# A change to a kernel

A Trainium2 kernel in raw Bass. Each change is traced through the code before it is run; then its result is given, and at the end why.

## The inputs

From the reference program:

~~~python
D_MODEL = 1024
BATCH = 1
SEQ = 256
DEPTH = 2
N_MIXERS = 2
N_A_LAYERS = (DEPTH + 1) // 2
N_B_LAYERS = DEPTH // 2
CHUNK = 128
GATE_WIDTH = D_MODEL
GATE_GROUPS = 8
GATE_GROUP_DIM = GATE_WIDTH // GATE_GROUPS
WINDOW_DILATIONS = ((128, 1), (512, 4), (2048, 16))
N_DIL_GROUPS = len(WINDOW_DILATIONS)
ATT_HEADS = 8
HEAD_DIM = 64
ATT_WIDTH = ATT_HEADS * HEAD_DIM
N_BUCKETS = 32
MAX_EXACT = N_BUCKETS // 2
REL_MAX_DISTANCE = max(w for w, _ in WINDOW_DILATIONS)
D_FF = 4 * D_MODEL
EPS = 1e-6
NEG_INF = -1e30
CHUNK_2 = 64
POOL_WINDOWS = (2, 4, 8, 16)
N_POOL_GROUPS = len(POOL_WINDOWS)
POOL_GROUP_DIM = D_MODEL // N_POOL_GROUPS
CONV_WIDTH = 3
D_FF_2 = ((8 * D_MODEL // 3 + 255) // 256) * 256
N_SUB = 3
N_MOD = 3
RMS_EPS = 1e-6
N_POOL_LAYERS = (DEPTH + 1) // 2
N_CONV_LAYERS = DEPTH // 2
_drawn_inputs = setup_inputs
def setup_inputs(seed=0):
    out = dict(first_inputs(seed))
    for name, value in second_inputs(seed + 1).items():
        if name != "x":
            out[name + "_2"] = value
    return out
def setup_inputs(seed=0):
    import zlib
    import numpy as np
    out = dict(_drawn_inputs(seed))
    spreads = {}
    factors = {'a_ln_b': 4.474}
    for name, (base, spread) in spreads.items():
        noise = np.random.default_rng([zlib.crc32(name.encode()), seed]).standard_normal(out[name].shape)
        drawn = base * np.exp(spread * noise) if base else spread * noise
        out[name] = __import__('jax').numpy.asarray(drawn.astype(out[name].dtype))
    for name, factor in factors.items():
        out[name] = (out[name] * factor).astype(out[name].dtype)
    return out
~~~

## The kernel

This version passes the check below. Parts that the changes do not touch are left out, as marked.

~~~python
from contextlib import ExitStack
import math
import numpy as np
import concourse.bass as bass
from concourse import mybir
ALU = mybir.AluOpType
ACT = mybir.ActivationFunctionType
AX_X = mybir.AxisListType.X
F32 = mybir.dt.float32
F32R = mybir.dt.float32r
P = 128
D = 1024
KT = D // P
TOKENS = 256
TT = TOKENS // P
SLAB = 2048
UPK = 4
UPN = SLAB // UPK
DOWNK = SLAB // D
RING = 5
LEAD = 3
FILL = 4
NORM_FILLS = TT * KT // FILL
EPS = 1e-6
D_FF = 4 * D
D_FF_2 = ((8 * D // 3 + 255) // 256) * 256
HALF = UPN // 2
COLS = D // 2
MLP_CHUNKS = D_FF // UPN
FFN_CHUNKS = D_FF_2 // HALF
HEADS = 8
# ... lines 32 to 37 stand in the diff
GROUPS = 8
ADA_COLS = 9 * D
ADA_UNITS = ADA_COLS // UPN
POOL_WINDOWS = (2, 4, 8, 16)
POOLS = len(POOL_WINDOWS)
CONV_W = 3
ROWS = {}
for _name, _n in (("mix", 2 * KT), ("mlp", 2 * KT), ("norm", 6 * KT), ("convw", CONV_W * KT), ("bs", GROUPS), ("c", KT)):
    ROWS[_name] = (sum(n for _, n in ROWS.values()), _n)
N_ROWS = sum(n for _, n in ROWS.values())
ADA_AT = {"mlp0": 0, "qkv": MLP_CHUNKS, "mlp1": MLP_CHUNKS + 2, "ffn0": ADA_UNITS, "ffn1": ADA_UNITS + FFN_CHUNKS - 2}
MODS = {"mlp1": (0,), "ffn0": (1, 2), "ffn1": (3,), "ffn2": (4, 5)}
MOD_FILLS = 2 * KT // FILL
# ... lines 51 to 58 stand in the diff
    longest = max(w for w, _ in WINDOWS)
    for g, (window, dil) in enumerate(WINDOWS):
        for i in range(VLEN):
            d = TOKENS - 1 - i
            if d < 0 or d % dil or d // dil > window // dil:
                m[N_BUCKETS, g, i] = NEG_INF * HD ** 0.5
# ... lines 65 to 67 left out
            m[b, g, i] = HD ** 0.5
    return m
def pool_weights():
    full = np.zeros((len(POOL_WINDOWS), TOKENS, TOKENS), np.float64)
# ... lines 72 to 75 left out
    both = np.concatenate([full[:, :P, :], full[:, P:, P:]], axis=2)
    return np.ascontiguousarray(both.transpose(1, 0, 2).astype(np.float32))
class Phase:
    def __init__(self, slab, up, tr, split, norm):
        self.slab, self.up, self.tr, self.split, self.norm = slab, up, tr, split, norm
def mid_fill(p, name, c):
    return p.tr + NORM_FILLS + TT * c + (MOD_FILLS * len(MODS.get(name, ())) if c else 0)
def plan():
    def fused(name, slabs, chunks):
        fills = NORM_FILLS + TT * chunks + MOD_FILLS * len(MODS.get(name, ()))
        return name, slabs * chunks, chunks, fills, TT * chunks, 1
    parts = [
        ("setup", 0, 0, 3, 0, 0),
        ("gate_in", 8, 4, NORM_FILLS, 0, 1),
        ("positions", 0, 0, GROUPS, 0, 0),
# ... lines 91 to 98 stand in the diff
        ("pool", 1, 0, POOLS, 0, 1),
        fused("ffn1", 3, FFN_CHUNKS),
        fused("ffn2", 3, FFN_CHUNKS),
        ("conv_in", 12, 6, NORM_FILLS, 0, 1),
        ("conv_out", 4, 0, 2 * KT, 0, 0),
# ... lines 104 to 106 left out
    at, c = {}, [0, 0, 0, 0, 0]
    for name, *n in parts:
        at[name] = Phase(*c)
# ... lines 110 to 112 left out
def build(nc, x, mix_norm_g, mlp_norm_g, final_norm_g, a_w_in, a_ln_g, a_ln_b, a_w_s, a_b_s, a_w_out,
# ... lines 114 to 116 left out
    at = plan()
    N_SLABS = at["end"].slab
    ctx = ExitStack()
    with ctx:
        def sb(name, shape, dt=F32):
            return ctx.enter_context(nc.sbuf_tensor(name, shape, dt))
        def sem(name):
            return ctx.enter_context(nc.semaphore(name))
        raw_at = -(-nc.sbuf_base // 32) * 32
        raw = sb("raw", [P, RING, SLAB])
        w_lo = nc.alloc_sbuf_tensor_at("w_lo", [P, RING, SLAB], F32R, offset=raw_at)
        w_hi = sb("w_hi", [P, RING, SLAB], F32R)
        ada_raw = sb("ada_raw", [P, 2, SLAB])
        ada_acc = sb("ada_acc", [P, ADA_COLS])
        res = sb("res", [P, TT, D])
# ... lines 132 to 145 stand in the diff
        vecT = sb("vecT", [P, N_ROWS])
        adabT = sb("adabT", [P, 2, 72])
        cond = sb("cond", [P, KT])
        sumsq = sb("sumsq", [P, TT, 2])
        msq = sb("msq", [P, TT])
# ... lines 151 to 155 left out
        den = sb("den", [P, 2 * HEADS])
        rden = sb("rden", [P, 2 * HEADS])
        nmx = sb("nmx", [P, 2 * HEADS])
# ... lines 159 to 165 left out
        ws_raw = region[:, 6144:7168].rearrange("p (g n) -> p g n", g=GROUPS)
        ws_T = region[:, 7168:8192].rearrange("p (g n) -> p g n", g=GROUPS)
        rows = region[0:N_ROWS, 8192:8320]
        rows_b = region[0:72, 8320:8576].rearrange("p (l n) -> p l n", l=2)
        tail = ADA_COLS - NG * VLEN
# ... lines 171 to 176 stand in the diff
        gF = region[:, 4096:5120]
        pool_y = region[:, 4096:6144].rearrange("p (k n) -> p k n", k=KT)
        ps_B = region[:, 6144:7168]
        pool_w = region[:, 7168:7168 + POOLS * 3 * P].rearrange("p (w n) -> p w n", w=POOLS)
        b_tok = region[:, 3072:5120].rearrange("p (t n) -> p t n", t=TT)
        uT = region[:, 5120:5120 + KT * (TOKENS + 2)].rearrange("p (k n) -> p k n", k=KT)
        conv = region[:, 7184:7184 + KT * TOKENS].rearrange("p (k n) -> p k n", k=KT)
        up_ps = ctx.enter_context(nc.psum_tensor("up_ps", [P, TT, UPN], F32))
        acc = ctx.enter_context(nc.psum_tensor("acc", [P, TT, D], F32))
        tr_ps = ctx.enter_context(nc.psum_tensor("tr_ps", [P, 2, 512], F32))
        raw_landed = [sem(f"raw_landed{i}") for i in range(RING)]
        ada_landed = [sem(f"ada_landed{i}") for i in range(2)]
        x_landed, small_landed = sem("x_landed"), sem("small_landed")
        ln_landed, mask_landed = sem("ln_landed"), sem("mask_landed")
# ... lines 191 to 197 stand in the diff
        consts_ready, ws_masked = sem("consts_ready"), sem("ws_masked")
        up0_ready, acc_ready = sem("up0_ready"), sem("acc_ready")
        tr_ready, tr_hi, tr_read = sem("tr_ready"), sem("tr_hi"), sem("tr_read")
        y_half, xT_ready = sem("y_half"), sem("xT_ready")
        res_ready, sumsq_ready, rstd_ready = ([sem(f"{n}{t}") for t in range(TT)]
                                              for n in ("res_ready", "sumsq_ready", "rstd_ready"))
        xn_ready = sem("xn_ready")
        msq_ready = sem("msq_ready")
        gelu_done, relu_done, mlp_mid = sem("gelu_done"), sem("relu_done"), sem("mlp_mid")
        var_ready, ln_rstd, vn_ready, mix_ready, gated = (sem("var_ready"), sem("ln_rstd"), sem("vn_ready"),
                                                          sem("mix_ready"), sem("gated"))
        cond_ready = sem("cond_ready")
# ... lines 210 to 216 stand in the diff
        pool_landed, sums_ready, pool_lo = sem("pool_landed"), sem("sums_ready"), sem("pool_lo")
        conv_copied, u_ready, conv_hi, conv_lo = sem("conv_copied"), sem("u_ready"), sem("conv_hi"), sem("conv_lo")
        conv_step = sem("conv_step")
        dve_step = sem("dve_step")
        block = ctx.enter_context(nc.Block())
        NORM = {n: at[n].norm for n in ("gate_in", "mlp0", "qkv", "mlp1", "final1", "ffn0", "pool", "ffn1", "ffn2",
                                        "conv_in", "ffn3", "final2")}
        XN = {n: i for i, n in enumerate(n for n in NORM if n != "final1")}
        XT = {n: i for i, n in enumerate(n for n in XN if n not in ("pool", "final2"))}
        SUBS = ["ffn0", "pool", "ffn1", "ffn2", "conv_in", "ffn3"]
        up_view = lambda r: r.rearrange("p (k n) -> p k n", k=UPK)
        down_view = lambda r: r.rearrange("p (k n) -> p k n", k=DOWNK)
        ffn_view = lambda r: r.rearrange("p (k h n) -> p k h n", k=UPK, h=2)
# ... lines 230 to 237 stand in the diff
            srcs = {"mix": mix_norm_g.rearrange("l (k p) -> (l k) p", p=P),
                    "mlp": mlp_norm_g.rearrange("l (k p) -> (l k) p", p=P),
                    "norm": norm_g_2.rearrange("l s (k p) -> (l s k) p", p=P),
                    "convw": conv_w_2.rearrange("j w (k p) -> (j w k) p", p=P),
                    "bs": a_b_s[0],
                    "c": c_2.rearrange("b (k p) -> (b k) p", p=P)}
            for name, (r0, n) in ROWS.items():
                sp.dma_start(rows[r0:r0 + n, :], srcs[name]).then_inc(small_landed, 16)
            sp.dma_start(rows_b, ada_b_2.rearrange("l (k p) -> k l p", p=P)).then_inc(small_landed, 16)
            sp.dma_start(ws_raw, a_w_s[0].rearrange("g t s -> t g s")).then_inc(ws_landed, 16)
            def load(g, src, view):
                slot = g % RING
                if g >= RING:
                    sp.wait_ge(slab_used, g - RING + 1)
                dst = view(raw[:, slot, :])
                for h in range(2):
                    if len(src.shape) == 4:
                        part = (slice(None), slice(None), h)
                    else:
                        k = src.shape[1] // 2
                        part = (slice(None), slice(h * k, (h + 1) * k))
                    sp.dma_start(dst[part], src[part]).then_inc(raw_landed[slot], 16)
            def down_src(w, row):
                return w[bass.ds(row, DOWNK * P), :].rearrange("(k p) n -> p k n", p=P)
# ... lines 262 to 265 left out
            for n, chunk in enumerate((2, 3, 0, 1)):
# ... lines 267 to 269 left out
                if n == 1:
                    sp.dma_start(ln_g, a_ln_g.to_broadcast([P, D])).then_inc(ln_landed, 16)
                    sp.dma_start(ln_b, a_ln_b.to_broadcast([P, D])).then_inc(ln_landed, 16)
                    sp.dma_start(rel[0:N_BUCKETS, :], rel_bias).then_inc(mask_landed, 16)
                    sp.dma_start(mask_sb, masks).then_inc(mask_landed, 16)
# ... lines 275 to 277 left out
            def mlp(name, layer):
# ... lines 279 to 282 left out
                def down(g, j):
                    for s in range(2):
                        load(g + s, down_src(w_down[layer], j * UPN + s * DOWNK * P), down_view)
# ... lines 286 to 290 left out
            sp.wait_ge(bias_sb_ready, 1)
            sp.dma_start(bias_rows.rearrange("(h n) -> h n", h=HEADS), bias_v).then_inc(bias_stored, 16)
            mlp("mlp0", 0)
            g0 = at["qkv"].slab
            for c in range(9):
                for s in range(2):
# ... lines 297 to 307 stand in the diff
            def gate_rows(layer):
                if layer:
                    sp.wait_ge(res_ready[1], 2 * NORM["ffn2"])
                for s in range(3):
                    sp.dma_start(gate_B[:, s, :], ada_b_2[layer:layer + 1, (3 * s + 2) * D:(3 * s + 3) * D]
                                 .to_broadcast([P, D])).then_inc(row_landed, 16)
            def ffn(name, idx, rows_of=None):
                g0 = at[name].slab
                layer, which = divmod(idx, 2)
# ... lines 317 to 328 left out
            sp.dma_start(pool_w, means).then_inc(pool_landed, 16)
            sp.dma_start(ps_B, pool_scale_2.to_broadcast([P, D])).then_inc(ps_landed, 16)
# ... lines 331 to 344 left out
            sp.dma_start(gF, final_g_2.rearrange("(a n) -> a n", a=1).to_broadcast([P, D])).then_inc(gF_landed, 16)
            for t in range(TT):
                for c in range(2):
                    sp.wait_ge(xn_ready, 4 * XN["final2"] + 2 * t + c + 1)
                    sp.dma_start(out[0, t * P:(t + 1) * P, c * COLS:(c + 1) * COLS], xn[:, t, c * COLS:(c + 1) * COLS])\
                        .then_inc(out_stored, 16)
            sp.wait_ge(out_stored, 32 * TT)
        @block.gpsimd
        def _(pool):
            nc.gpsimd.memset(flip[:, :, :], 0.0).then_inc(consts_ready, 1)
# ... lines 355 to 363 left out
            pool.wait_ge(ws_landed, 16)
            nc.gpsimd.affine_select(out=ws_raw, in_=ws_raw, compare_op=ALU.is_ge, fill=0.0, base=0,
                                    pattern=[[0, GROUPS], [-1, P]], channel_multiplier=1).then_inc(ws_masked, 1)
            def inverse_root(src, dst, ready):
                nc.gpsimd.tensor_tensor(dst, src, neg_half[:, 0:1], ALU.pow).then_inc(ready, 1)
            scaled = [0]
            def root_of(src, by, op, t, ready):
                nc.gpsimd.tensor_scalar(msq[:, t:t + 1], src, by, EPS, op, ALU.add).then_inc(msq_ready, 1)
# ... lines 372 to 388 left out
        def _(act):
            def split_hi(n):
                if n < N_SLABS:
                    slot = n % RING
                    act.wait_ge(raw_landed[slot], 32 * (n // RING + 1))
                    nc.scalar.activation(w_hi[:, slot, :], raw[:, slot, :], ACT.Copy).then_inc(hi_ready, 1)
            def ahead(g):
                split_hi(g + LEAD)
            def hi_part(dst, tr):
                act.wait_ge(tr_ready, tr + 1)
                src = tr_ps[:, tr % 2, 0:dst.shape[1] * P].rearrange("p (f n) -> p f n", n=P)
                nc.scalar.activation(dst, src, ACT.Copy).then_inc(tr_hi, 1)
            def squares(n, t):
                for c in range(2):
# ... lines 403 to 407 left out
                    nc.scalar.activation(xn[:, t, cols], res[:, t, cols], ACT.Square, scale=D ** -0.5,
                                         accum_out=sumsq[:, t, c:c + 1]).then_inc(sumsq_ready[t], 1)
            def norm_out(name, t, gain_of):
                for b in range(KT // FILL):
                    fill = at[name].tr + (KT // FILL) * t + b
                    act.wait_ge(tr_ready, fill + 1)
                    for q in range(FILL):
                        k = b * FILL + q
                        scale, bias = gain_of(k)
                        dst, src = xn[:, t, k * P:(k + 1) * P], tr_ps[:, fill % 2, q * P:(q + 1) * P]
# ... lines 418 to 452 left out
            c0 = ROWS["c"][0]
# ... lines 454 to 459 left out
            for c in range(4):
                ahead(g)
                dst = (g_v, g_u)[c // 2]
# ... lines 463 to 477 left out
            def mlp(name):
# ... lines 479 to 481 left out
                def hidden(c, t, g):
# ... lines 483 to 486 left out
                    nc.scalar.activation(pre[:, t, :], up_ps[:, t, :], ACT.Relu).then_inc(relu_done, 1)
                    act.wait_ge(relu_done, 2 * (m0 + c) + t + 1)
                    nc.scalar.activation(mid[:, t, :], pre[:, t, :], ACT.Square).then_inc(mlp_mid, 1)
# ... lines 490 to 520 left out
            stage = [mid, pre, xn]
            for c in range(6):
                g = p.slab + 2 * c
                ahead(g)
                for t in range(TT):
# ... lines 526 to 529 left out
                    nc.scalar.activation(stage[c % 3][:, t, 0:UPN], up_ps[:, t, :], ACT.Copy).then_inc(qkv_copied, 1)
                ahead(g + 1)
            for b in range(3):
                g = p.slab + 12 + 2 * b
                if b < 2:
                    load_ada(ADA_AT["qkv"] + b, 0)
                ahead(g)
                for t in range(TT):
# ... lines 538 to 540 left out
                        act.wait_ge(slab_used, g + 2)
                    act.wait_ge(bias_stored, 16)
                    nc.scalar.activation(v_tok[:, t, b * UPN:(b + 1) * UPN], up_ps[:, t, :], ACT.Copy)\
                        .then_inc(qkv_copied, 1)
                if b < 2:
# ... lines 546 to 577 stand in the diff
                s = sub % 3
                return lambda k: (gain[:, s, k:k + 1], mod[:, s, k:k + 1])
            def ffn(name):
                p = at[name]
                unit0 = ADA_AT.get(name)
                def gates(c, t, g):
# ... lines 584 to 587 left out
                    nc.scalar.activation(pre[:, t, 0:HALF], up_ps[:, t, 0:HALF], ACT.Silu).then_inc(silu_done, 1)
# ... lines 589 to 617 left out
            for q in range(POOLS):
                fill = at["pool"].tr + q
                act.wait_ge(tr_ready, fill + 1)
# ... lines 621 to 625 left out
                a.then_inc(tr_read, 1)
# ... lines 627 to 634 left out
            for c in range(6):
                ahead(g)
                if c // 2 != 1:
                    dst = xn if c < 2 else b_tok
# ... lines 639 to 645 left out
                if c == 4:
                    for k in range(KT):
                        act.wait_ge(tr_ready, at["conv_out"].tr + k + 1)
                        nc.scalar.activation(uT[:, k, CONV_W - 1:], tr_ps[:, (at["conv_out"].tr + k) % 2, 0:TOKENS],
                                             ACT.Copy).then_inc(tr_read, 1)
# ... lines 651 to 653 left out
            for k in range(0, KT, 2):
                act.wait_ge(tr_read, at["conv_out"].tr + KT + k + 2)
                nc.scalar.activation(xT_hi[:, k:k + 2, :], conv[:, k:k + 2, :], ACT.Copy).then_inc(conv_hi, 1)
# ... lines 657 to 662 left out
        def _(dve):
            steps = [0]
            def own(ins):
                ins.then_inc(dve_step, 1)
                steps[0] += 1
                dve.wait_ge(dve_step, steps[0])
# ... lines 669 to 674 left out
            def ahead(g):
                split_lo(g + LEAD)
            def lo_part(hi, lo, tr, h):
                dve.wait_ge(tr_hi, h + 1)
                src = tr_ps[:, tr % 2, 0:lo.shape[1] * P].rearrange("p (f n) -> p f n", n=P)
                nc.vector.tensor_tensor(lo, src, hi.bitcast(F32), ALU.subtract).then_inc(tr_read, 1)
# ... lines 681 to 686 left out
            def norm_split(name, t, ks=range(0, KT, 2)):
                for k in ks:
# ... lines 689 to 693 left out
                    src = xn[:, t, k * P:(k + 2) * P].rearrange("p (k n) -> p k n", n=P)
                    hi, lo = xT_hi[:, k:k + 2, t * P:(t + 1) * P], xT_lo[:, k:k + 2, t * P:(t + 1) * P]
# ... lines 696 to 722 left out
            def ada(u, s):
                col = (u % ADA_UNITS) * UPN
                dst = ada_acc[:, col:col + UPN]
                dve.wait_ge(ada_landed[s], 16 * (u + 1))
                for q in range(UPK):
                    k = s * UPK + q
                    src = ada_raw[:, s, q * UPN:(q + 1) * UPN]
# ... lines 730 to 752 left out
            def residual(g, product, gate=None, sub=None):
                def products(t, c):
# ... lines 755 to 761 left out
                    src = acc[:, t, cols]
                    if gate is not None:
                        own(nc.vector.scalar_tensor_tensor(out=xn[:, t, cols], in0=src, scalar=gate,
                                                           in1=gate_B[:, sub % 3, cols], op0=ALU.mult, op1=ALU.mult))
                        src = xn[:, t, cols]
# ... lines 767 to 780 left out
            for c in range(4):
                ahead(g)
                if c == 1:
                    p = at["positions"]
                    for q in range(GROUPS):
                        dve.wait_ge(tr_ready, p.tr + q + 1)
                        nc.vector.tensor_copy(ws_T[:, q, :], tr_ps[:, (p.tr + q) % 2, 0:P]).then_inc(tr_read, 1)
# ... lines 788 to 801 left out
                if c == 2:
                    dve.wait_ge(ln_landed, 32)
                    for t in range(TT):
# ... lines 805 to 808 left out
                        nc.vector.tensor_tensor(g_v[:, t, :], g_v[:, t, :], ln_b, ALU.add).then_inc(vn_ready, 1)
# ... lines 810 to 821 left out
            for n in range(NORM_FILLS):
                t, b = divmod(n, KT // FILL)
                tiles = (slice(None), slice(b * FILL, (b + 1) * FILL), slice(t * P, (t + 1) * P))
# ... lines 825 to 828 left out
            def mlp(name):
# ... lines 830 to 832 left out
                def transposed(c):
                    for t in range(TT):
                        tiles = (slice(None), slice(None), slice(t * P, (t + 1) * P))
# ... lines 836 to 858 left out
            tr0 = p.tr + NORM_FILLS
            for c in range(6):
                g = p.slab + 2 * c
                ahead(g)
                for n in ((), (c - 1,), (c - 1, c))[c % 3]:
                    for t in range(TT):
                        tr = tr0 + TT * n + t
                        dve.wait_ge(tr_ready, tr + 1)
                        nc.vector.tensor_copy(qkT[:, 4 * n:4 * n + 4, t * P:(t + 1) * P],
                                              tr_ps[:, tr % 2, :].rearrange("p (f n) -> p f n", n=P))\
                            .then_inc(tr_read, 1)
                ahead(g + 1)
            for b in range(3):
                g = p.slab + 12 + 2 * b
                ahead(g)
                if b < 2:
# ... lines 875 to 913 stand in the diff
                dve.wait_ge(rstd_ready[t], NORM[name] + 1)
                for c in range(2):
                    cols = slice(c * COLS, (c + 1) * COLS)
                    nc.vector.scalar_tensor_tensor(out=dst[:, t, cols], in0=res[:, t, cols], scalar=rstd[:, t:t + 1],
                                                   in1=gF[:, cols], op0=ALU.mult, op1=ALU.mult).then_inc(ready, 1)
            def gate(sub):
# ... lines 920 to 923 left out
                a = nc.vector.tensor_tensor(gate_B[:, s, :], acc[:, half, :], gate_B[:, s, :], ALU.add)
# ... lines 925 to 929 left out
            def ffn(name, sub, carried=None):
# ... lines 931 to 934 left out
                def gated_mid(c, t):
                    dve.wait_ge(silu_done, 2 * (f0 + c) + t + 1)
                    nc.vector.tensor_tensor(mid[:, t, 0:HALF], pre[:, t, 0:HALF], up_ps[:, t, HALF:UPN],
                                            ALU.mult).then_inc(ffn_mid, 1)
                def transposed(c, f=0):
                    for t in range(TT):
                        tiles = (slice(None), slice(f, f + 2), slice(t * P, (t + 1) * P))
# ... lines 942 to 987 left out
            for q in range(POOLS):
                dve.wait_ge(tr_read, at["pool"].tr + q + 1)
# ... lines 990 to 1009 left out
            for c in range(6):
# ... lines 1011 to 1021 left out
                if c == 4:
                    w0 = ROWS["convw"][0]
                    for j in reversed(range(CONV_W)):
                        for k in range(KT):
                            tap = vecT[:, w0 + KT * j + k:w0 + KT * j + k + 1]
                            if j == CONV_W - 1:
                                dve.wait_ge(tr_read, q.tr + k + 1)
# ... lines 1029 to 1039 left out
            def conv_split(k):
                dve.wait_ge(conv_hi, k // 2 + 1)
                nc.vector.tensor_tensor(xT_lo[:, k:k + 2, :], conv[:, k:k + 2, :], xT_hi[:, k:k + 2, :].bitcast(F32),
                                        ALU.subtract).then_inc(conv_lo, 1)
            for k in range(KT):
                tr = q.tr + KT + k
                dve.wait_ge(tr_ready, tr + 1)
                nc.vector.tensor_tensor(conv[:, k, :], conv[:, k, :], tr_ps[:, tr % 2, 0:TOKENS], ALU.mult)\
                    .then_inc(tr_read, 1)
# ... lines 1049 to 1063 left out
        def _(pe):
            def mm(dst, a, b, start=False, stop=False):
                return nc.tensor.matmul(dst, a, b, start=start, stop=stop, skip_group_check=True)
# ... lines 1067 to 1101 left out
            def down_halves(g, t, hi, lo, k0, between=None):
                for c in range(2):
                    if c and between is not None:
                        between()
                    last = down_tile(g, t, hi, lo, k0, False, (c,), True)
                    if (t, c) != (TT - 1, 1):
                        last.then_inc(acc_ready, 1)
                return last
            def down_slab(g, hi, lo, k0, start, ready=None):
                pe.wait_ge(lo_ready, g + 1)
                for t in range(TT):
                    if ready is not None:
# ... lines 1114 to 1130 stand in the diff
                if tr >= 2:
                    pe.wait_ge(tr_read, tr - 1)
                return tr_ps[:, tr % 2, :]
            def turn(src, t, f0, n, tr, order=ident):
# ... lines 1135 to 1144 stand in the diff
                for t in range(TT):
                    last = nc.tensor.transpose(dst[:, t * P:(t + 1) * P], src[:, t, f * P:(f + 1) * P], ident)
                last.then_inc(tr_ready, 1)
            def turn_norm(name, t):
                for b in range(KT // FILL):
                    pe.wait_ge(xn_ready, 4 * XN[name] + 2 * t + b + 1)
                    if (t, b) == (0, 0):
                        pe.wait_ge(tr_read, at[name].tr)
                    turn(xn, t, b * FILL, FILL, at[name].tr + (KT // FILL) * t + b)
            def first_chunk(name, turned=True):
                g = at[name].slab
# ... lines 1156 to 1168 left out
            for n, src in ((0, rows), (1, rows_b[:, 0, :]), (2, rows_b[:, 1, :])):
                if n >= 2:
                    pe.wait_ge(tr_read, n - 1)
                w = src.shape[0]
                nc.tensor.transpose(tr_ps[:, n % 2, 0:w], src, ident[0:w, 0:w]).then_inc(tr_ready, 1)
            g = at["gate_in"].slab
            first_chunk("gate_in", turned=False)
            for c in range(1, 4):
                up_chunk(g + 2 * c, free=(gelu_done, 2 * (c - 1) + 1))
                if c == 1:
                    p = at["positions"]
                    pe.wait_ge(ws_masked, 1)
                    pe.wait_ge(tr_read, p.tr)
                    for q in range(GROUPS):
                        nc.tensor.transpose(bank(p.tr + q)[:, 0:P], ws_raw[:, q, :], ident).then_inc(tr_ready, 1)
                    pe.wait_ge(mask_landed, 32)
                    for n in range(NG):
                        c0 = n * VLEN
                        while c0 < (n + 1) * VLEN:
# ... lines 1188 to 1190 left out
                            c0 = c1
# ... lines 1192 to 1207 left out
            def modulation(name, sub, half):
                fill = mid_fill(at[name], name, 0) + TT + MOD_FILLS * MODS[name].index(sub)
                pe.wait_ge(ada_step, 8 * ((sub // 3) * ADA_UNITS + 6 * (sub % 3) + 4))
                for q in range(half * MOD_FILLS // 2, (half + 1) * MOD_FILLS // 2):
                    dst = bank(fill + q)
# ... lines 1213 to 1215 left out
                    last.then_inc(tr_ready, 1)
            def mlp(name, after, early=True):
# ... lines 1218 to 1223 left out
                def between(s, t):
# ... lines 1225 to 1244 left out
                down_tile(gb + 3, 0, hT_hi, hT_lo, 2, False)
                turn_mid(c, 0)
                down_tile(gb + 3, 1, hT_hi, hT_lo, 2, False).then_inc(slab_used, 1)
                turn_mid(c, 1)
                down_last(gb + 4, hT_hi, hT_lo, 0, False, (mid_fill(p, name, c), 1),
                          (lambda: turn_norm(after, 0)) if early else None)
                if not early:
                    turn_norm(after, 0)
            mlp("mlp0", "qkv")
            p = at["qkv"]
            stage = [mid, pre, xn]
            tr0 = p.tr + NORM_FILLS
# ... lines 1257 to 1263 stand in the diff
                    if c == 0:
                        first_chunk("qkv")
                    else:
                        up_chunk(p.slab + 2 * c, free=(qkv_copied, 2 * (c - 1) + 1))
                    if b:
                        qk_turn(b - 1, i)
                qk_turn(2, i)
            for b in range(3):
                up_chunk(p.slab + 12 + 2 * b, free=(qkv_copied, 2 * (6 + b - 1) + 1))
# ... lines 1273 to 1325 stand in the diff
                pe.wait_ge(ada_step, 8 * ((sub // 3) * ADA_UNITS + 6 * s + 6))
                for c in range(2):
                    n = (3 * s + 2) * D + c * 512
                    last = mm(acc[:, GATE_HALF[sub], c * 512:(c + 1) * 512], ones[:, :], ada_acc[:, n:n + 512],
                              start=True, stop=True)
                last.then_inc(gate_ps_ready, 1)
            def ffn(name, after):
                p = at[name]
                f0 = FFN_AT[name] * FFN_CHUNKS
                g = p.slab
# ... lines 1336 to 1339 left out
                def between(s, t):
# ... lines 1341 to 1365 left out
                ready = mid_fill(p, name, c - 1)
# ... lines 1367 to 1371 left out
                pe.wait_ge(tr_read, ready + 3)
                down_halves(gb + 3, 0, hT_hi, hT_lo, 2)
                down_tile(gb + 2, 1, hT_hi, hT_lo, 0, False).then_inc(slab_used, 1)
                pe.wait_ge(tr_read, ready + 4)
                down_halves(gb + 3, 1, hT_hi, hT_lo, 2,
                            (lambda: turn_norm(after, 0)) if after in XT else None).then_inc(slab_used, 1)
# ... lines 1378 to 1380 left out
            for q in range(POOLS):
                dst = up_ps[:, q // 2, (q % 2) * TOKENS:(q % 2 + 1) * TOKENS]
# ... lines 1383 to 1386 left out
            pe.wait_ge(xn_ready, 4 * XN["pool"] + 4)
            for q in range(POOLS):
                dst = bank(p.tr + q)
                for f in range(2):
                    tiles = [xn[:, t, (2 * q + f) * P:(2 * q + f + 1) * P] for t in range(TT)]
                    c0 = f * TOKENS
# ... lines 1393 to 1395 left out
                last.then_inc(tr_ready, 1)
            pe.wait_ge(lo_ready, p.slab + 1)
# ... lines 1398 to 1439 left out
def kernel(**inputs):
# ... lines 1441 to 1449 left out
    bias_rows = nc.dram_tensor("bias_rows", (HEADS * NG * VLEN,), F32).ap()
# ... lines 1451 to 1455 left out
~~~

## The check

Each version is built for the chip and then run in the instruction-level simulator with its race detector on. The run must end, and the outputs must be finite and agree with the reference within bounds. A version can fail by a data race, a semaphore race, a deadlock, NaN or inf, wrong values, a read of memory that it has not written, or a refusal by the build. The simulator fills memory that was never written with NaN and refuses most reads of bytes that still belong to an earlier tile.

## Change 1, to the kernel above

~~~diff
--- before.py
+++ after.py
@@ -32,6 +32,9 @@
 HD = 64
 WINDOWS = ((128, 1), (512, 4), (2048, 16))
 NG = len(WINDOWS)
+PAIRS = HEADS // 2
+ITEMS = 4 * PAIRS
+GROUP_AT = ((0, 1, 2), (2, 0, 1))
 N_BUCKETS = 32
 VLEN = 3 * P
 NEG_INF = -1e30
@@ -51,8 +54,9 @@
 GATES = {"ffn0": (0, 1), "ffn1": (2,), "ffn2": (3, 4), "ffn3": (5,)}
 GATE_HALF = {sub: n for subs in GATES.values() for n, sub in enumerate(subs)}
 FFN_AT = {"ffn0": 0, "ffn1": 1, "ffn2": 2, "ffn3": 3}
-def tr_of(u):
-    return 3 * (u // 2) + u % 2
+def attn_fill(i):
+    p, r = divmod(i, 4)
+    return 6 * p + (0, 1, 2, 4)[r]
 def bucket_masks():
     m = np.zeros((N_BUCKETS + 1, NG, VLEN), np.float32)
     exact = N_BUCKETS // 2
@@ -91,8 +95,8 @@
         ("gate_out", 4, 0, NORM_FILLS, NORM_FILLS, 0),
         fused("mlp0", 4, MLP_CHUNKS),
         ("qkv", 18, 9, NORM_FILLS + 6 * TT, 0, 1),
-        ("attn", 0, 0, 3 * HEADS, 0, 0),
-        ("attn_out", 2, 0, TT, TT, 0),
+        ("attn", 0, 0, 6 * PAIRS, 0, 0),
+        ("attn_out", 2, 0, 0, 0, 0),
         fused("mlp1", 4, MLP_CHUNKS),
         ("final1", 0, 0, 0, 0, 1),
         fused("ffn0", 3, FFN_CHUNKS),
@@ -132,14 +136,12 @@
         xn = sb("xn", [P, TT, D])
         xT_at = -(-nc.sbuf_base // 32) * 32
         xT_hi = sb("xT_hi", [P, KT, TOKENS], F32R)
-        o_tok = nc.alloc_sbuf_tensor_at("o_tok", [P, TT, HEADS * HD], F32, offset=xT_at)
         xT_lo = sb("xT_lo", [P, KT, TOKENS], F32R)
+        probs_n = nc.alloc_sbuf_tensor_at("probs_n", [P, 2 * KT * TOKENS], F32, offset=xT_at)
         mid = sb("mid", [P, TT, UPN])
         pre = sb("pre", [P, TT, UPN])
-        hT_at = -(-nc.sbuf_base // 32) * 32
         hT_hi = sb("hT_hi", [P, 4, TOKENS], F32R)
         hT_lo = sb("hT_lo", [P, 4, TOKENS], F32R)
-        bias_t = nc.alloc_sbuf_tensor_at("bias_t", [P, 2, NG, TOKENS], F32, offset=hT_at)
         flip = sb("flip", [P, 2, P])
         ident = flip[:, 1, :]
         ones = sb("ones", [P, P])
@@ -171,6 +173,7 @@
         rel = ada_acc[0:N_BUCKETS + 1, tail - NG * HEADS:tail]
         mask_sb = ada_acc[0:N_BUCKETS + 1, tail:ADA_COLS].rearrange("p (g n) -> p g n", g=NG)
         bias_v = ada_acc[0:HEADS, tail:ADA_COLS]
+        bias_t = ada_acc[:, 5 * D:8 * D].rearrange("p (b e g n) -> p b e g n", b=2, e=2, g=NG)
         qkT = region[:, 0:6144].rearrange("p (f n) -> p f n", f=24)
         v_tok = region[:, 6144:9216].rearrange("p (t n) -> p t n", t=TT)
         gate_B = region[:, 0:3072].rearrange("p (s n) -> p s n", s=3)
@@ -191,7 +194,7 @@
         bias_stored = sem("bias_stored")
         bias_landed = [sem(f"bias_landed{i}") for i in range(2)]
         row_landed, gF_landed, ps_landed = sem("row_landed"), sem("gF_landed"), sem("ps_landed")
-        ws_landed, o_ready = sem("ws_landed"), sem("o_ready")
+        ws_landed = sem("ws_landed")
         out_stored = sem("out_stored")
         hi_ready, lo_ready, slab_used = sem("hi_ready"), sem("lo_ready"), sem("slab_used")
         ada_step = sem("ada_step")
@@ -210,7 +213,8 @@
         bias_ps_ready, bias_sb_ready = sem("bias_ps_ready"), sem("bias_sb_ready")
         qkv_copied = sem("qkv_copied")
         score_ready, logit_ready, prob_ready = sem("score_ready"), sem("logit_ready"), sem("prob_ready")
-        pv_ready = sem("pv_ready")
+        norm_ready = sem("norm_ready")
+        pv_ready, o_hi, o_lo = sem("pv_ready"), sem("o_hi"), sem("o_lo")
         silu_done, ffn_mid = sem("silu_done"), sem("ffn_mid")
         mod_ready = sem("mod_ready")
         gate_ps_ready, gate_ready = sem("gate_ps_ready"), sem("gate_ready")
@@ -230,8 +234,26 @@
         def up_src(w, s, col):
             return w[s * 512:(s + 1) * 512, bass.ds(col, UPN)].rearrange("(k p) n -> p k n", p=P)
         def load_bias(eng, h):
-            skew = bass.AP(tensor=bias_rows.tensor, offset=h * NG * VLEN, ap=[[1, P], [VLEN, NG], [1, TOKENS]])
-            eng.dma_start(bias_t[:, h % 2], skew).then_inc(bias_landed[h % 2], 16)
+            e, b = h % 2, h // 2 % 2
+            for j, n, count in (((0, 0, NG),), ((0, 2, 1), (1, 0, 2)))[e]:
+                skew = bass.AP(tensor=bias_rows.tensor, offset=(h * NG + n) * VLEN, ap=[[1, P], [VLEN, count], [1, TOKENS]])
+                eng.dma_start(bias_t[:, b, e, j:j + count], skew).then_inc(bias_landed[b], 16)
+        def item(i):
+            p, r = divmod(i, 4)
+            return p, r // 2, r % 2
+        def logits_of(t, e):
+            src = xn[:, e, 0:NG * TOKENS] if t else mid[:, :, :].rearrange("p t n -> p (t n)")[:, e * NG * P:(e + 1) * NG * P]
+            return src.rearrange("p (g n) -> p g n", g=NG)
+        def probs_of(t, e):
+            c0 = (0, 2 * NG * P)[t] + e * NG * P * (t + 1)
+            return probs_n[:, c0:c0 + NG * P * (t + 1)]
+        def turned_of(p, e, k):
+            flat = ada_raw[:, p % 2, :]
+            if k == 0:
+                return flat[:, e * NG * TOKENS:(e + 1) * NG * TOKENS].rearrange("p (g n) -> p g n", g=NG)
+            if e == 0:
+                return flat[:, 2 * NG * TOKENS:2 * NG * TOKENS + NG * P].rearrange("p (g n) -> p g n", g=NG)
+            return pre[:, p % 2, 0:NG * P].rearrange("p (g n) -> p g n", g=NG)
         @block.sync
         def _(sp):
             sp.dma_start(res[:, :, :], x.rearrange("b (t p) n -> p (b t) n", p=P)).then_inc(x_landed, 16)
@@ -297,11 +319,12 @@
                     load(g0 + 2 * c + s, up_src(b_w_qkv[0], s, c * UPN), up_view)
             sp.wait_ge(bias_stored, 16)
             g = at["attn_out"].slab
-            load(g, down_src(b_w_out[0], 0), down_view)
-            sp.wait_ge(xn_ready, 4 * XN["qkv"] + 4)
-            for h in range(2):
+            for s in range(2):
+                load(g + s, down_src(b_w_out[0], s * DOWNK * P), down_view)
+            for h in range(HEADS):
+                if h >= 4 and h % 2 == 0:
+                    sp.wait_ge(logit_ready, 2 * h - 4)
                 load_bias(sp, h)
-            load(g + 1, down_src(b_w_out[0], DOWNK * P), down_view)
             mlp("mlp1", 1)
             sp.wait_ge(xn_ready, 4 * XN["mlp1"] + 4)
             sp.dma_start(gF, final_norm_g.rearrange("(a n) -> a n", a=1).to_broadcast([P, D])).then_inc(gF_landed, 16)
@@ -546,32 +569,39 @@
                     load_ada(ADA_AT["qkv"] + b, 1)
                     ahead(g + 1)
             p = at["attn"]
-            def probs(u):
-                t = u % 2
-                act.wait_ge(logit_ready, u + 1)
-                pt = xn[:, t, 0:NG * P * (t + 1)]
-                nc.scalar.activation(pt, pt, ACT.Exp, bias=nmx[:, u:u + 1], scale=-1.0, accum_out=den[:, u:u + 1])\
+            def probs(i):
+                pair, t, e = item(i)
+                act.wait_ge(logit_ready, i + 1)
+                pt = logits_of(t, e)[:, :, 0:P * (t + 1)]
+                nc.scalar.activation(pt, pt, ACT.Exp, bias=nmx[:, i:i + 1], scale=-1.0, accum_out=den[:, i:i + 1])\
                     .then_inc(prob_ready, 1)
-                if t == 1 and u // 2 + 2 < HEADS:
-                    load_bias(act, u // 2 + 2)
-            def copy_probs(u):
-                for a in range(1 + u % 2):
-                    tr = p.tr + tr_of(u) + a
+            def copy_probs(i):
+                pair, t, e = item(i)
+                if (t, e) == (0, 0) and pair >= 2:
+                    act.wait_ge(pv_ready, pair - 1)
+                for k in range(t + 1):
+                    tr = p.tr + attn_fill(i) + k
                     act.wait_ge(tr_ready, tr + 1)
-                    if a == 0 and u >= 2:
-                        act.wait_ge(pv_ready, u - 1)
-                    nc.scalar.activation((mid, pre)[u % 2][:, :, :].rearrange("p t n -> p (t n)")[:, a * 384:(a + 1) * 384],
-                                         tr_ps[:, tr % 2, 0:384], ACT.Copy).then_inc(tr_read, 1)
-            for u in range(2 * HEADS):
-                probs(u)
-                if u == 1:
+                    dst = turned_of(pair, e, k)
+                    if k == 0:
+                        dst = dst[:, :, t * P:(t + 1) * P]
+                    nc.scalar.activation(dst, tr_ps[:, tr % 2, 0:NG * P].rearrange("p (g n) -> p g n", g=NG), ACT.Copy)\
+                        .then_inc(tr_read, 1)
+            def out_hi(pair):
+                act.wait_ge(pv_ready, pair + 1)
+                nc.scalar.activation(hT_hi[:, pair, :], up_ps[:, 1, 0:TOKENS], ACT.Copy).then_inc(o_hi, 1)
+            act.wait_ge(ada_step, 8 * (ADA_AT["qkv"] + 2))
+            for i in range(ITEMS):
+                probs(i)
+                if i >= 2:
+                    copy_probs(i - 2)
+                if i > 4 and i % 4 == 3:
+                    out_hi(i // 4 - 1)
+                if i == ITEMS - 4:
                     ahead(at["attn"].slab - 1)
-                if u >= 1:
-                    copy_probs(u - 1)
-            copy_probs(2 * HEADS - 1)
-            p = at["attn_out"]
-            for t in range(TT):
-                hi_part(hT_hi[:, :, t * P:(t + 1) * P], p.tr + t)
+            copy_probs(ITEMS - 2)
+            copy_probs(ITEMS - 1)
+            out_hi(PAIRS - 1)
             enter("mlp1", lambda k: vec("mlp", KT + k), [last("mlp1") - 1], [last("mlp1")])
             mlp("mlp1")
             def affine(sub):
@@ -875,39 +905,44 @@
                     ada(ADA_AT["qkv"] + b, 0)
                     ahead(g + 1)
                     ada(ADA_AT["qkv"] + b, 1)
-            def logits(u):
-                h, t = divmod(u, 2)
+            def logits(i):
+                pair, t, e = item(i)
                 nk = P * (t + 1)
-                dve.wait_ge(score_ready, u + 1)
-                if t == 0:
-                    dve.wait_ge(bias_landed[h % 2], 16 * (h // 2 + 1))
-                if u >= 2:
-                    dve.wait_ge(tr_ready, at["attn"].tr + tr_of(u - 1))
-                dst = xn[:, t, 0:NG * nk].rearrange("p (g n) -> p g n", g=NG)
+                if e == 0:
+                    dve.wait_ge(score_ready, i // 2 + 1)
+                if (t, e) == (0, 0):
+                    dve.wait_ge(bias_landed[pair % 2], 48 * (pair // 2 + 1))
+                if t:
+                    src = acc[:, :, :].rearrange("p t n -> p (t n)")[:, e * NG * TOKENS:(e + 1) * NG * TOKENS]
+                else:
+                    src = (up_ps[:, 0, 0:NG * P], acc[:, 1, COLS:COLS + NG * P])[e]
                 nc.vector.tensor_tensor_reduce(
-                    out=dst, in0=acc[:, t, 0:NG * TOKENS].rearrange("p (g n) -> p g n", g=NG)[:, :, 0:nk],
-                    in1=bias_t[:, h % 2, :, TOKENS - nk:TOKENS], scale=-HD ** -0.5, scalar=-NEG_INF, op0=ALU.add,
-                    op1=ALU.min, accum_out=nmx[:, u:u + 1]).then_inc(logit_ready, 1)
-            def attended(u):
-                h, t = divmod(u, 2)
-                dve.wait_ge(prob_ready, u + 1)
-                own(nc.vector.reciprocal(rden[:, u:u + 1], den[:, u:u + 1]))
-                dve.wait_ge(pv_ready, u + 1)
-                c0 = (h % 4) * P + (h % 2) * HD
-                nc.vector.tensor_scalar(o_tok[:, t, h * HD:(h + 1) * HD], up_ps[:, t, c0:c0 + HD],
-                                        rden[:, u:u + 1], None, ALU.mult).then_inc(o_ready, 1)
-            for u in range(2 * HEADS):
-                logits(u)
-                if u == 2:
-                    ahead(at["attn"].slab - 1)
-                if u >= 2:
-                    attended(u - 2)
-            attended(2 * HEADS - 2)
-            attended(2 * HEADS - 1)
-            p = at["attn_out"]
-            for t in range(TT):
-                tiles = (slice(None), slice(None), slice(t * P, (t + 1) * P))
-                lo_part(hT_hi[tiles], hT_lo[tiles], p.tr + t, p.split + t)
+                    out=logits_of(t, e)[:, :, 0:nk], in0=src.rearrange("p (g n) -> p g n", g=NG),
+                    in1=bias_t[:, pair % 2, e, :, TOKENS - nk:TOKENS], scale=-HD ** -0.5, scalar=-NEG_INF, op0=ALU.add,
+                    op1=ALU.min, accum_out=nmx[:, i:i + 1]).then_inc(logit_ready, 1)
+            def normalise(i):
+                pair, t, e = item(i)
+                dve.wait_ge(prob_ready, i + 1)
+                own(nc.vector.reciprocal(rden[:, i:i + 1], den[:, i:i + 1]))
+                if i >= 4:
+                    dve.wait_ge(tr_ready, at["attn"].tr + attn_fill(i - 4) + t + 1)
+                src = logits_of(t, e)[:, :, 0:P * (t + 1)]
+                nc.vector.tensor_scalar(probs_of(t, e).rearrange("p (g n) -> p g n", g=NG), src, rden[:, i:i + 1], None,
+                                        ALU.mult).then_inc(norm_ready, 1)
+            def out_lo(pair):
+                dve.wait_ge(o_hi, pair + 1)
+                nc.vector.tensor_tensor(hT_lo[:, pair, :], up_ps[:, 1, 0:TOKENS], hT_hi[:, pair, :].bitcast(F32), ALU.subtract)\
+                    .then_inc(o_lo, 1)
+            logits(0)
+            logits(1)
+            for i in range(ITEMS):
+                if i + 2 < ITEMS:
+                    logits(i + 2)
+                normalise(i)
+                if i > 4 and i % 4 == 3:
+                    out_lo(i // 4 - 1)
+            ahead(at["attn"].slab - 1)
+            out_lo(PAIRS - 1)
             enter("mlp1", residual(last("mlp1"), 2), [last("mlp1") - 1], [last("mlp1")])
             mlp("mlp1")
             def final(name, dst, t, ready):
@@ -1114,17 +1149,21 @@
                         pe.wait_ge(tr_read, ready[0] + (t + 1) * ready[1])
                     last = down_tile(g, t, hi, lo, k0, start)
                 last.then_inc(slab_used, 1)
-            def down_last(g, hi, lo, k0, start, ready=None, between=None):
+            def down_last(g, hi, lo, k0, start, ready=None, between=None, pairs=False):
                 for t in range(TT):
                     if ready is not None:
                         pe.wait_ge(tr_read, ready[0] + (t + 1) * ready[1])
                     if t == 0:
                         pe.wait_ge(lo_ready, g + 1)
+                        if pairs:
+                            pe.wait_ge(o_lo, PAIRS // 2)
                     last = down_tile(g, t, hi, lo, k0, start)
                     if t == 1:
                         last.then_inc(slab_used, 1)
                     else:
                         pe.wait_ge(lo_ready, g + 2)
+                        if pairs:
+                            pe.wait_ge(o_lo, PAIRS)
                     last = down_halves(g + 1, t, hi, lo, k0 + 2, between if t else None)
                 last.then_inc(slab_used, 1)
             def bank(tr):
@@ -1135,10 +1174,7 @@
                 dst = bank(tr)
                 for q in range(n):
                     tile = src[:, t, (f0 + q) * P:(f0 + q + 1) * P]
-                    if order is ident:
-                        last = nc.tensor.transpose(dst[:, q * P:(q + 1) * P], tile, ident)
-                    else:
-                        last = mm(dst[:, q * P:(q + 1) * P], tile, order, start=True, stop=True)
+                    last = nc.tensor.transpose(dst[:, q * P:(q + 1) * P], tile, order)
                 last.then_inc(tr_ready, 1)
             def turn_tokens(src, f, tr):
                 dst = bank(tr)
@@ -1257,7 +1293,7 @@
             def qk_turn(n, i):
                 pe.wait_ge(qkv_copied, 2 * n + 2 + 6 * i)
                 for t in range(TT):
-                    turn(stage[n], t, 0, 4, tr0 + TT * (n + 3 * i) + t, order=flip[:, i, :])
+                    turn(stage[n], t, 0, 4, tr0 + TT * (n + 3 * i) + t, flip[:, i, :])
             for i in range(2):
                 for b in range(3):
                     c = 3 * i + b
@@ -1273,53 +1309,55 @@
             p = at["attn"]
             pe.wait_ge(tr_read, p.tr)
             pe.wait_ge(qkv_copied, 18)
-            def scores(u):
-                h, t = divmod(u, 2)
-                rows_h = slice((h % 2) * HD, (h % 2 + 1) * HD)
-                if u >= 2:
-                    pe.wait_ge(logit_ready, u - 1)
-                for n in range(NG):
-                    last = mm(acc[:, t, n * TOKENS:n * TOKENS + P * (t + 1)],
-                              qkT[rows_h, 4 * n + h // 2, t * P:(t + 1) * P],
-                              qkT[rows_h, 12 + 4 * n + h // 2, 0:P * (t + 1)], start=True, stop=True)
+            def scores(s):
+                pair, t = divmod(s, 2)
+                if s >= 2:
+                    pe.wait_ge(logit_ready, 2 * s - 2)
+                nk = P * (t + 1)
+                for j in range(NG):
+                    for e in range(2):
+                        rows_h = slice(e * HD, (e + 1) * HD)
+                        n = GROUP_AT[e][j]
+                        if t:
+                            dst = acc[:, :, :].rearrange("p t n -> p (t n)")[:, (e * NG + j) * nk:(e * NG + j + 1) * nk]
+                        else:
+                            dst = (up_ps[:, 0, j * nk:(j + 1) * nk], acc[:, 1, COLS + j * nk:COLS + (j + 1) * nk])[e]
+                        last = mm(dst, qkT[rows_h, 4 * n + pair, t * P:(t + 1) * P], qkT[rows_h, 12 + 4 * n + pair, 0:nk],
+                                  start=True, stop=True)
                 last.then_inc(score_ready, 1)
-            def turn_probs(u):
-                t = u % 2
-                pe.wait_ge(prob_ready, u + 1)
-                for a in range(1 + t):
-                    tr = p.tr + tr_of(u) + a
-                    pe.wait_ge(tr_read, tr - 1)
-                    for q in range(3):
-                        m = 3 * a + q
-                        last = nc.tensor.transpose(tr_ps[:, tr % 2, q * P:(q + 1) * P],
-                                                   xn[:, t, m * P:(m + 1) * P], ident)
+            def turn_probs(i):
+                pair, t, e = item(i)
+                pe.wait_ge(norm_ready, i + 1)
+                src = probs_of(t, e).rearrange("p (g k n) -> p g k n", g=NG, n=P)
+                for k in range(t + 1):
+                    tr = p.tr + attn_fill(i) + k
+                    dst = bank(tr)
+                    for j in range(NG):
+                        last = nc.tensor.transpose(dst[:, j * P:(j + 1) * P], src[:, j, k, :], flip[:, 0, :])
                     last.then_inc(tr_ready, 1)
-            def attend(u):
-                h, t = divmod(u, 2)
-                pe.wait_ge(tr_read, p.tr + tr_of(u + 1))
-                if u >= 2:
-                    pe.wait_ge(o_ready, u - 1)
-                blocks = [(n, k) for n in range(NG) for k in range(t + 1)]
-                src = (mid, pre)[u % 2][:, :, :].rearrange("p t n -> p (t n)")
-                for m, (n, k) in enumerate(blocks):
-                    last = mm(up_ps[:, t, (h % 4) * P:(h % 4 + 1) * P], src[:, m * P:(m + 1) * P],
-                              v_tok[:, k, n * UPN + (h // 2) * P:n * UPN + (h // 2 + 1) * P],
-                              start=(m == 0), stop=(m == len(blocks) - 1))
+            def attend(pair):
+                pe.wait_ge(tr_read, p.tr + 6 * (pair + 1))
+                if pair:
+                    pe.wait_ge(o_lo, pair)
+                for j in range(NG):
+                    for k in range(TT):
+                        for e in range(2):
+                            n = GROUP_AT[e][j]
+                            c0 = n * UPN + (2 * pair + e) * HD
+                            last = mm(up_ps[e * HD:(e + 1) * HD, 1, k * P:TOKENS], v_tok[:, k, c0:c0 + HD],
+                                      turned_of(pair, e, k)[:, j, :], start=(j == 0 and k == 0), stop=(j == NG - 1 and k == 1))
                 last.then_inc(pv_ready, 1)
             scores(0)
             scores(1)
-            turn_probs(0)
-            for u in range(2 * HEADS):
-                if u + 2 < 2 * HEADS:
-                    scores(u + 2)
-                if u + 1 < 2 * HEADS:
-                    turn_probs(u + 1)
-                attend(u)
+            for i in range(ITEMS):
+                turn_probs(i)
+                if i % 2 and i // 2 + 2 < 2 * PAIRS:
+                    scores(i // 2 + 2)
+                if i > 4 and i % 4 == 2:
+                    attend(i // 4 - 1)
+            attend(PAIRS - 1)
             p = at["attn_out"]
-            pe.wait_ge(o_ready, 2 * HEADS)
-            for t in range(TT):
-                turn(o_tok, t, 0, 4, p.tr + t, order=flip[:, 0, :])
-            down_last(p.slab, hT_hi, hT_lo, 0, True, (p.tr, 1), lambda: turn_norm("mlp1", 0))
+            down_last(p.slab, hT_hi, hT_lo, 0, True, between=lambda: turn_norm("mlp1", 0), pairs=True)
             mlp("mlp1", "ffn0", False)
             def gate(sub):
                 s = sub % 3
~~~

### Trace

1. Hunks in order.
- Constants `PAIRS`=4, `ITEMS`=16, `GROUP_AT`; `attn_fill` replaces `tr_of`.
- Plan: `attn` keeps 24 fills, `attn_out` loses its fills and splits.
- SBUF: `o_tok` goes, `probs_n` [128, 4096] aliases `xT_hi`+`xT_lo`, `bias_t` moves to `ada_acc[:, 5120:8192]`.
- Semaphores: `o_ready` goes; `norm_ready`, `o_hi`, `o_lo` come.
- `load_bias` issues 1 or 2 DMAs. New views lie in `xn`, `mid`, `probs_n`, `ada_raw`, `pre`.
- SP issues all eight bias loads; the `xn_ready` wait goes.
- ACT: `probs`, `copy_probs`, `out_hi`. DVE: `logits`, `normalise`, `out_lo`.
- PE: `down_last(pairs)`, `turn` always by `transpose`, new `scores`, `turn_probs`, `attend`.

2. Fill counts. `attn_fill` gives 0,1,2,4 | 6,7,8,10 | ... | 18,19,20,22; items with t=1 take two fills, so the last is 23 and the total 24 matches `6 * PAIRS`. `attend` waits for `tr_read` at `p.tr + 6 * (pair + 1)`, which is every copy of that pair. The counts agree.

3. Bias loads. Even heads issue one DMA and odd heads two, so a pair adds 48 to `bias_landed[b]`; DVE waits 48, 48, 96, 96 for pairs 0 to 3. For e=1, slot 0 gets group 2 and slots 1,2 get groups 0,1, which is `GROUP_AT[1]`. Head 4 waits `logit_ready` 4 and head 6 waits 8, after the last read of the buffer by pairs 0 and 1, so two pairs never share a semaphore in flight. The largest offset is (7·3)·384 + 127 + 384 + 255 = 8830, and for count 3 at h=6: 6912+127+768+255 = 8062, both below 9216.

4. Does `bias_t` collide with `ada`? Unit u writes columns 512u onward, with `ADA_UNITS`=18. `mlp0` covers units 0 to 7, `qkv` 8 and 9 (up to column 5120), `mlp1` starts at 10 (column 5120). `tail` = 9216−1152 = 8064, so `rel` (8040..8064) and the start of `mask_sb`/`bias_v` overlap `bias_t` up to 8192. The loads follow `sp.wait_ge(bias_stored, 16)`, which follows `bias_sb_ready`, hence the matmuls that read `rel` and `mask_sb`. Unit 10 is written by DVE after its own logits, with the `o_hi` wait of `out_lo` between. Whether `ada` overwrites or adds at k=0 lies in lines left out. Nothing printed collides.

5. PSUM banks. `up_ps` is U0,U1; `acc` flat is A0 (0..511), A1, A2, A3 (1536..2047). t=0 scores use U0 (e=0) and `acc[:, 1, 512:896]` = A3 (e=1). t=1 scores use flat 0..767 (e=0) and 768..1535 (e=1). The Trainium skill, page "PSUM — Partial Sum Buffer", says different row tiles must not write one bank at the same time. Issue order for t=1: (j0,e0) A0, (j0,e1) 768 → A1, (j1,e0) 256 → A0, (j1,e1) 1024 → A2, (j2,e0) 512 → A1, (j2,e1) 1280 → A2. Neighbours always differ in bank. A1 is written by e=1 (second) and e=0 (fifth), with two matmuls between, one on each row tile, and no semaphore. Matmuls complete in program order, but an overlap of these two is not excluded by a wait; this stays a risk. Each matmul has start and stop, so cleared bits harm nothing.

6. PE against DVE on those banks. `scores(s)` waits `logit_ready` 2s−2: s=2 waits 2 (items 0,1 read U0, A3), s=3 waits 4 (items 2,3 read A0..A2), s=7 waits 12. While DVE reads items 2,3, PE writes none of A0..A2. `scores(0)` follows `qkv_copied` 18. U1 is written by `attend`, read by ACT after `pv_ready`, by DVE after `o_hi`, and rewritten after `o_lo` ≥ pair. The three engines take turns.

7. Accumulation in `attend`. e=0 writes partitions 0..63, e=1 partitions 64..127, so each `start` clears only its own quadrants. The start matmul covers columns 0..255; k=1 adds to 128..255 with a [128,128] operand. The bits hold for all six terms.

8. Logit buffers. `logits(i)` overwrites the buffer of item i−4. Its readers were ACT `probs(i−4)` and DVE `normalise(i−4)`. DVE waited `prob_ready` i−3 earlier. `normalise(i−4)` stands before `normalise(i−3)`, whose `own` waits on a later reciprocal, and `logits(i)` comes after that. First writes to `xn` and `mid` follow `score_ready`, behind PE's `qk_turn` reads. `xn[:, e, 0:768]` and `mid` 0..767 fit.

9. `probs_n`. Offsets 0, 384, 768, 1536, ending at 2304 of 4096. The first write follows `prob_ready`, `logit_ready`, `score_ready`, so PE's last `up_chunk` read of `xT` is complete. Reuse waits `tr_ready` at `attn_fill(i − 4) + t + 1`: i=6 gives 4, fills 2 and 3 done. The accumulator `nmx` and `den` reads are guarded by `logit_ready` and `prob_ready`.

10. `turned_of`. Columns 0..1535 and 1536..1919 of `ada_raw[:, p % 2]` fit 2048. `act.wait_ge(ada_step, 8 * (ADA_AT["qkv"] + 2))` = 80 covers DVE's reads of unit 9. Pair 2 waits `pv_ready` 1, pair 3 waits 2. The `mlp1` loads of `ada_raw` come from ACT after `out_hi(3)` waited `pv_ready` 4.

11. Deadlock. PE i=1: `scores(2)` needs logits 0,1, issued first. DVE i=2: `logits(4)` needs `score_ready` 3, given. PE i=2 needs `tr_read` for fill 0, copied at ACT i=2 after `probs(2)`; fill 3 needs `copy_probs(1)` at ACT i=3 after `probs(3)`, whose logits DVE issued at i=1. PE i=3: fill 4 needs fill 2, and fill 5 needs fill 3, copied by `copy_probs(2)` at ACT i=4 after `probs(4)`; `logits(4)` precedes `normalise(2)`, so it is available. PE i=4,5 need fills 4,5 from ACT i=5, after `logits(5)` at DVE i=3. `logits(6)` at DVE i=4 needs `scores(3)`, issued after `turn_probs(3)`, which needs `normalise(3)` at DVE i=3 and `copy_probs(2)`, behind `probs(4)`. `attend(0)` at PE i=6 needs ACT i=5. DVE `out_lo(0)` at i=7 needs ACT i=7, which needs `logits(7)` and fills 7. `attend(1)` at i=10 finds `o_lo` 1. SP issues its two slab loads (slab_used from qkv) before the biases. No cycle appears.

12. Values and `turn`. `transpose` now takes `flip[:, i, :]`. The earlier code sent the non-identity case through `mm`; the Trainium skill, page "TensorE: Matmul & The Clock Gate", describes a transpose only with an identity, and whether the builder accepts a permutation is not shown. If it computes `in.T @ order`, queries stay reversed within a tile, and `flip[:, 0, :]` in `turn_probs` restores them, replacing the flip in the removed `o_tok` turn. Output rows are head 2·pair+e at e·64, so `hT[:, pair]` holds features pair·128 onward. `down_last` waits `o_lo` 2 and 4 for k 0,1 and 2,3; its `acc` writes follow all logits through the `norm_ready` 16 wait of `turn_probs(15)`.

13. Weighing. No certain fault shows in the printed lines. The riskiest new access is the reuse of `ada_raw` and `ada_acc`, closed by the `ada_step` 80 wait and by `bias_stored`. Open risks are the two row tiles in A1 and the permuted transpose. The version is expected to pass.

Verdict before the run: it passes the check (chance of passing: 62 in 100).

### Result

The version failed with a data race.

~~~text
PsumBankConflict: PSUM bank conflict (core 0): PE WRITE(acc) and the earlier PE WRITE(acc) both use PSUM bank 3, partitions 0-31, and nothing orders them: the earlier instruction is PE instruction #1704 and engine PE is only synchronized with PE instructions through #1696. PSUM collision: two Tensor Engine matmuls from different row tiles (stationary operands at SBUF partitions 64 and 0, tiling mode 64x128) write the same PSUM bank quadrant (partitions 0-127 and 0-127) without ordering. The PE array runs different row tiles of one tiling mode concurrently; on trn2 this is NRT error 1004 (PSUM_COLLISION) at 4 or more fp32 columns per matmul and silently wrong sums at 1-2 columns.
Prior Instruction I-7040 :  PE Matmult out=[dt.float32@acc_set+768:[[2048, 128], [1, 256]]] in=[dt.float32@region_set+595968:[[9232, 64], [1, 256]], dt.float32@region_set+593024:[[9232, 64], [1, 128]]] start_tensor_calc=True stop_tensor_calc=True tile_size=(64, 128) tile_position=(64, 0) 
Current Instruction I-7043 :  PE Matmult out=[dt.float32@acc_set+512:[[2048, 128], [1, 256]]] in=[dt.float32@region_set+5120:[[9232, 64], [1, 256]], dt.float32@region_set+2176:[[9232, 64], [1, 128]]] start_tensor_calc=True stop_tensor_calc=True tile_size=(64, 128) tile_position=(0, 0) 
~~~

## Trying a fix

Step 5 found it: `acc_set+768`, tile position (64, 0), is its second matmul (j=0, e=1), and `acc_set+512`, position (0, 0), its fifth (j=2, e=0). Bank 3 is A1. Queue order alone does not separate row tiles; the fifth needs a wait on the second.

~~~diff
--- before.py
+++ after.py
@@ -214,5 +214,5 @@
         qkv_copied = sem("qkv_copied")
         score_ready, logit_ready, prob_ready = sem("score_ready"), sem("logit_ready"), sem("prob_ready")
-        norm_ready = sem("norm_ready")
+        norm_ready, score_half = sem("norm_ready"), sem("score_half")
         pv_ready, o_hi, o_lo = sem("pv_ready"), sem("o_hi"), sem("o_lo")
         silu_done, ffn_mid = sem("silu_done"), sem("ffn_mid")
@@ -1318,4 +1318,6 @@
                     for e in range(2):
                         rows_h = slice(e * HD, (e + 1) * HD)
+                        if t and (j, e) == (2, 0):
+                            pe.wait_ge(score_half, pair + 1)
                         n = GROUP_AT[e][j]
                         if t:
@@ -1325,4 +1327,6 @@
                         last = mm(dst, qkT[rows_h, 4 * n + pair, t * P:(t + 1) * P], qkT[rows_h, 12 + 4 * n + pair, 0:nk],
                                   start=True, stop=True)
+                        if t and (j, e) == (0, 1):
+                            last.then_inc(score_half, 1)
                 last.then_inc(score_ready, 1)
             def turn_probs(i):
~~~

Each pair's t=1 scores raise `score_half` once, on the e=1 matmul into A1, and PE waits for `pair + 1` before e=0 enters A1. The increment precedes its wait in one queue, so no deadlock follows. Across pairs `logit_ready` orders A1; U0, A0, A2 and A3 each see one row tile. One more semaphore is needed. The permuted transpose, and faults the race hid, remain the main risk. Chance of passing: 77 in 100.

The patched version passed the check.

The run confirms the cause and accepts one semaphore more; the patched version was not run on a chip. The patch cures the fault: `score_half` rises when the first matmul into A1 completes, and the e=0 matmul into A1 waits for that count. The printed `scores` shows no other bank shared by its two row tiles.

## Why change 1 failed

The Trainium skill, page "PSUM — Partial Sum Buffer", gives the rule: different row tiles must not write one bank at the same time, and software must order them. Before the change, each `scores(u)` used one row tile and reused its columns only after `pe.wait_ge(logit_ready, u - 1)`. On a chip, that page gives error 1004 for such an overlap at 4 or more columns; whether this pair overlaps in time is not run.

The trace in hindsight. Step 5 found the exact pair and the rule, then stopped: "an overlap of these two is not excluded by a wait; this stays a risk." Step 13 listed it as open and still said "No certain fault shows in the printed lines." The two matmuls in between and completion in program order are no substitute for a wait: by the message the PE array runs different row tiles of one tiling mode concurrently, and the check counted neither as an order. The printed `scores` has only the `logit_ready` wait ahead of its loop, skipped for s=1, so the pair is unordered in every t=1 call. That was enough to forecast a failure by a data race.

Step 13 also called the reuse of `ada_raw` and `ada_acc` the riskiest new access; that reuse stands unchanged in the patched version, which passed.

Step 3 miscounted: the largest bias offset is for h=7, n=2, (21+2)·384 + 127 + 255 = 9214, not 8830, still below 9216. The second risk named, `transpose` with `flip`, stands unchanged in the patched version, which settles it for the build and the simulator, not for a chip.

To carry over. When a kernel issues matmuls from different row tiles (here stationary operands at partitions 0 and 64), map each output to its bank of 512 fp32 columns. Two matmuls from different row tiles of one tiling mode that write the same bank and quadrant need a wait or an explicit drain between them; the wait must follow the first one's completion, either directly, as with `score_half`, or through another engine, as with `logit_ready`. Program order and matmuls in between do not replace it.
